# Order of the GpSimd work within a step of the expert phase, and the hand-over from the up-projection to the down-projection on VectorE

A Trainium2 kernel in raw Bass, reviewed for correctness before it was run.

## The reference

~~~python
import math
import jax, jax.numpy as jnp
from jax import lax
import numpy as np
D_MODEL = 1024
BATCH = 1
SEQ = 512
DEPTH = 1
CHUNK = 64
QUERY_BLOCK = 2 * CHUNK
SB_HEADS = 8
SB_HEAD_DIM = 64
SB_WIDTH = SB_HEADS * SB_HEAD_DIM
CONV_GROUPS = 8
CONV_WIDTH = D_MODEL // 2
CONV_K = 3
N_BRANCHES = 2
IN_WIDTH = 3 * SB_WIDTH + 3 * CONV_WIDTH + N_BRANCHES * D_MODEL
PEER_HEADS = 8
PEER_QUERY_DIM = 256
PEER_HALF = PEER_QUERY_DIM // 2
N_KEYS = 128
N_EXPERTS = N_KEYS * N_KEYS
PEER_TOPK = 16
PEER_TOKEN_BLOCK = 128
RMS_EPS = 1e-6
kernel_name = 'hybrid_stickbreak_shortconv_peer'
def rms_norm(x, gain):
    x32 = x.astype(jnp.float32)
    y = x32 * lax.rsqrt(jnp.mean(x32 * x32, axis=-1, keepdims=True) + RMS_EPS)
    return (y * gain.astype(jnp.float32)).astype(x.dtype)
def stick_breaking_attention(q, k, v):
    b, h, t, dh = q.shape
    n_blk = t // QUERY_BLOCK
    scale = dh ** -0.5
    k32 = k.astype(jnp.float32)
    v32 = v.astype(jnp.float32)
    q_blocks = q.reshape(b, h, n_blk, QUERY_BLOCK, dh).transpose(2, 0, 1, 3, 4)
    key_pos = jnp.arange(t)
    def one_block(args):
        q_blk, blk = args
        z = jnp.einsum('bhqd,bhkd->bhqk', q_blk.astype(jnp.float32), k32) * scale
        q_pos = blk * QUERY_BLOCK + jnp.arange(QUERY_BLOCK)
        mask = key_pos[None, :] < q_pos[:, None]
        log_1m_beta = jnp.where(mask, jax.nn.log_sigmoid(-z), 0.0)
        stick = lax.cumsum(log_1m_beta, axis=3, reverse=True) - log_1m_beta
        att = jnp.where(mask, jnp.exp(jax.nn.log_sigmoid(z) + stick), 0.0)
        return jnp.einsum('bhqk,bhkd->bhqd', att, v32)
    out = lax.map(one_block, (q_blocks, jnp.arange(n_blk)))
    return out.transpose(1, 2, 0, 3, 4).reshape(b, h, t, dh).astype(q.dtype)
def short_conv_mixer(b_gate, c_gate, u, conv_w, conv_b):
    z = c_gate * u
    y = lax.conv_general_dilated(
        z, conv_w.astype(z.dtype), window_strides=(1,), padding=[(CONV_K - 1, 0)],
        dimension_numbers=('NWC', 'WIO', 'NWC'), feature_group_count=CONV_WIDTH)
    return b_gate * (y + conv_b.astype(z.dtype))
def peer_ffn(x, w_q, sub_keys, expert_u, expert_v):
    b, t, d = x.shape
    n_blk = (b * t) // PEER_TOKEN_BLOCK
    x_blocks = x.reshape(n_blk, PEER_TOKEN_BLOCK, d)
    keys32 = sub_keys.astype(jnp.float32)
    def one_block(x_blk):
        n = x_blk.shape[0]
        q = (x_blk @ w_q).reshape(n, PEER_HEADS, 2, PEER_HALF).astype(jnp.float32)
        s = jnp.einsum('nhpc,hpkc->nhpk', q, keys32)
        top_s, top_i = lax.top_k(s, PEER_TOPK)
        cand_s = top_s[:, :, 0, :, None] + top_s[:, :, 1, None, :]
        cand_i = top_i[:, :, 0, :, None] * N_KEYS + top_i[:, :, 1, None, :]
        cand_s = cand_s.reshape(n, PEER_HEADS, PEER_TOPK * PEER_TOPK)
        cand_i = cand_i.reshape(n, PEER_HEADS, PEER_TOPK * PEER_TOPK)
        best_s, best_c = lax.top_k(cand_s, PEER_TOPK)
        expert_idx = jnp.take_along_axis(cand_i, best_c, axis=-1)
        gate = jax.nn.softmax(best_s, axis=-1)
        u_sel = expert_u[expert_idx]
        v_sel = expert_v[expert_idx]
        act = jax.nn.gelu(jnp.einsum('nhkd,nd->nhk', u_sel, x_blk).astype(jnp.float32), approximate=False)
        w = (gate * act).astype(v_sel.dtype)
        return jnp.einsum('nhk,nhkd->nd', w, v_sel)
    return lax.map(one_block, x_blocks).reshape(b, t, d).astype(x.dtype)
def hybrid_layer(x, norm_mix, w_in, conv_w, conv_b, w_branch_a, w_branch_b, w_out,
                 norm_ffn, w_q, sub_keys, expert_u, expert_v):
    b, t, _ = x.shape
    h = rms_norm(x, norm_mix)
    proj = h @ w_in
    o1 = SB_WIDTH
    o2 = 2 * SB_WIDTH
    o3 = 3 * SB_WIDTH
    o4 = o3 + CONV_WIDTH
    o5 = o4 + CONV_WIDTH
    o6 = o5 + CONV_WIDTH
    q, k, v, cb, cc, cu, gate_logits = jnp.split(proj, [o1, o2, o3, o4, o5, o6], axis=-1)
    def heads(a):
        return a.reshape(b, t, SB_HEADS, SB_HEAD_DIM).transpose(0, 2, 1, 3)
    att = stick_breaking_attention(heads(q), heads(k), heads(v))
    y_a = att.transpose(0, 2, 1, 3).reshape(b, t, SB_WIDTH) @ w_branch_a
    y_b = short_conv_mixer(cb, cc, cu, conv_w, conv_b) @ w_branch_b
    g = jax.nn.sigmoid(gate_logits.astype(jnp.float32)).reshape(b, t, N_BRANCHES, D_MODEL)
    merged = (g[:, :, 0, :] * y_a.astype(jnp.float32) + g[:, :, 1, :] * y_b.astype(jnp.float32)).astype(x.dtype)
    x = x + merged @ w_out
    x = x + peer_ffn(rms_norm(x, norm_ffn), w_q, sub_keys, expert_u, expert_v)
    return x
def setup_inputs(seed: int = 0) -> dict:
    key = jax.random.key(seed)
    ks = jax.random.split(key, 16)
    f32 = jnp.float32
    nrm = lambda k, shape, s: jax.random.normal(k, shape, f32) * s
    return {
        'x': nrm(ks[0], (BATCH, SEQ, D_MODEL), 1.0),
        'norm_mix': 1.0 + nrm(ks[1], (DEPTH, D_MODEL), 0.02),
        'w_in': nrm(ks[2], (DEPTH, D_MODEL, IN_WIDTH), D_MODEL ** -0.5),
        'conv_w': nrm(ks[3], (DEPTH, CONV_K, 1, CONV_WIDTH), CONV_K ** -0.5),
        'conv_b': nrm(ks[4], (DEPTH, CONV_WIDTH), 0.01),
        'w_branch_a': nrm(ks[5], (DEPTH, SB_WIDTH, D_MODEL), SB_WIDTH ** -0.5),
        'w_branch_b': nrm(ks[6], (DEPTH, CONV_WIDTH, D_MODEL), CONV_WIDTH ** -0.5),
        'w_out': nrm(ks[7], (DEPTH, D_MODEL, D_MODEL), D_MODEL ** -0.5),
        'norm_ffn': 1.0 + nrm(ks[8], (DEPTH, D_MODEL), 0.02),
        'w_q': nrm(ks[9], (DEPTH, D_MODEL, PEER_HEADS * PEER_QUERY_DIM), D_MODEL ** -0.5),
        'sub_keys': nrm(ks[10], (DEPTH, PEER_HEADS, 2, N_KEYS, PEER_HALF), PEER_HALF ** -0.5),
        'expert_u': nrm(ks[11], (DEPTH, N_EXPERTS, D_MODEL), D_MODEL ** -0.5),
        'expert_v': nrm(ks[12], (DEPTH, N_EXPERTS, D_MODEL), PEER_HEADS ** -0.5),
        'final_norm': 1.0 + nrm(ks[13], (D_MODEL,), 0.02),
    }
def reference(x, norm_mix, w_in, conv_w, conv_b, w_branch_a, w_branch_b, w_out,
              norm_ffn, w_q, sub_keys, expert_u, expert_v, final_norm):
    for layer in range(DEPTH):
        x = hybrid_layer(x, norm_mix[layer], w_in[layer], conv_w[layer], conv_b[layer],
                         w_branch_a[layer], w_branch_b[layer], w_out[layer],
                         norm_ffn[layer], w_q[layer], sub_keys[layer],
                         expert_u[layer], expert_v[layer])
    return rms_norm(x, final_norm)
_drawn_inputs = setup_inputs
def setup_inputs(seed=0):
    import zlib
    import numpy as np
    out = dict(_drawn_inputs(seed))
    spreads = {}
    factors = {'conv_b': 4.98, 'final_norm': 7.535, 'norm_ffn': 2.675}
    for name, (base, spread) in spreads.items():
        noise = np.random.default_rng([zlib.crc32(name.encode()), seed]).standard_normal(out[name].shape)
        drawn = base * np.exp(spread * noise) if base else spread * noise
        out[name] = __import__('jax').numpy.asarray(drawn.astype(out[name].dtype))
    for name, factor in factors.items():
        out[name] = (out[name] * factor).astype(out[name].dtype)
    return out
~~~

## The kernel before

This version deadlocked:

~~~text
DeadlockException: Deadlock detected!
simulate(): machine quiescent with 27 timeline(s) still parked — deadlock:
  core 0 I-3092: parked on DeviceAcquire { device: Engine { engine: PE, component: WAIT_STAGE }, role: OTHER, parts: DeviceParts { mask: 65535, mode: 0 } }
  core 0 I-3092: parked on SemWait { wait: SyncWait { sync_type: semaphore, id: 207, ant_name: Some("g_evac"), wait_mode: sem_ge_reg, wait_value: None, wait_reg: Some("PE_tmp_3089") }, receive_overhead_ns: 29 }
  core 0 I-3093: parked on DeviceAcquire { device: Engine { engine: PE, component: WAIT_STAGE }, role: OTHER, parts: DeviceParts { mask: 65535, mode: 0 } }
  core 0 I-3094: parked on DeviceAcquire { device: Engine { engine: PE, component: WAIT_STAGE }, role: OTHER, parts: DeviceParts { mask: 65535, mode: 0 } }
  core 0 I-3095: parked on DeviceAcquire { device: Engine { engine: PE, component: WAIT_STAGE }, role: OTHER, parts: DeviceParts { mask: 65535, mode: 0 } }
  core 0 I-3097: parked on DeviceAcquire { device: Engine { engine: PE, component: WAIT_STAGE }, role: OTHER, parts: DeviceParts { mask: 65535, mode: 0 } }
  core 0 I-4907: parked on SemWait { wait: SyncWait { sync_type: semaphore, id: 208, ant_name: Some("g_sum"), wait_mode: sem_ge_imm, wait_value: Some(9), wait_reg: None }, receive_overhead_ns: 4 }
  core 0 I-6720: parked on SemWait { wait: SyncWait { sync_type: semaphore, id: 189, ant_name: Some("hot_hi1"), wait_mode: sem_ge_imm, wait_value: Some(3), wait_reg: None }, receive_overhead_ns: 35 }
[cut]
~~~

Parts that the change does not touch are left out, as marked.

~~~python
from contextlib import ExitStack
import numpy as np
import concourse.bass as bass
from concourse import mybir
F = mybir.dt.float32
R = mybir.dt.float32r
U32 = mybir.dt.uint32
ALU = mybir.AluOpType
ACT = mybir.ActivationFunctionType
X = mybir.AxisListType.X
ds = bass.ds
P = 128
T = 512
D = 1024
NB = T // P
C = D // P
SBW = 512
CW = 512
HEADS = 8
PAIRS = HEADS // 2
HD = 64
CT = CW // P
KEYS = 128
LISTS = 16
TOPK = 16
EPS = 1e-6
NEG = -3.0e38
FAR = -1.0e30
KB = 1024
PRIMED = 1
# ... lines 31 to 34 left out
ROW = {0: 0, 1: 512, 3: 896, 2: 1024}
ZW = 1280
DB = NB - 1
DT = DB * P
SPARSE = NB - 1
SLOTS = HEADS * TOPK
STEPS = KEYS
RING, RING_D = 5, 7
# ... lines 43 to 47 left out
def mix_program(nc, sem, psum, m, a, acc, sT, const, u_raw, u_in, u_view, score, rank, gain, st):
# ... lines 49 to 90 left out
    S = {n: sem(n) for n in (
# ... lines 92 to 631 left out
def rank_stage(nc, sem, m, score):
# ... lines 633 to 640 left out
    EACH = 33
# ... lines 642 to 700 left out
ROUNDS = KEYS // G4 // 2
FIRST, EVERY = 12, 36
EACH_BLOCK = P // 8
BATCHES = DT // 8
def hot_step(k):
    return FIRST + EVERY * (k // EACH_BLOCK) + 2 * (k % EACH_BLOCK) + 2
HOT = {hot_step(k): k for k in range(BATCHES)}
SPREAD = {hot_step(k) + 2 + h: 2 * k + h for k in range(BATCHES) for h in range(2)}
GATHER = {hot_step(k) + 3 + h: 2 * k + h for k in range(BATCHES) for h in range(2)}
SEND = {hot_step(4 * q + 3) + 4: q for q in range(BATCHES // 4)}
PACE = ((8, 14, 6), (14, 38, 18), (38, 50, 15), (50, 74, 18), (74, 128, 71))
# ... lines 712 to 723 left out
PLAN = ring_plan()
def experts_program(nc, sem, psum, m, a, acc, sT, const, score, rank_of, gain, st, hd, gd, raw, u_in, u_view, out):
# ... lines 726 to 761 left out
    sums = [psum[:, i * T:(i + 1) * T] for i in range(2 * DB)]
    ut_full, ut_hi, ut_lo, u_mm, h_done, h_out, hot_ready, hot_hi, hot_lo, g_full = (
        [sem(f"{n}{i}") for i in range(2)] for n in (
            "ut_full", "ut_hi", "ut_lo", "u_mm", "h_done", "h_out", "hot_ready", "hot_hi", "hot_lo", "g_full"))
    S = {n: sem(n) for n in (
        "picks_f eq_hot eq_key found index_ready exp_in exp_out gate_norm sel_ready selT_full selT_in gate_split hot_eq "
# ... lines 768 to 771 left out
    Z = {n: sem("d_" + n) for n in "fn_in sum_full sq root vchain normed out var added".split()}
# ... lines 773 to 777 left out
    HALF = STEPS // 2
    ORDER = {SPARSE: 0, 0: 1, 1: 2, 2: 3}
    with nc.Block() as block:
        @block.sync
        def _(sp_):
            for free in (*ut_full, *u_mm, *h_done, *g_full, S["g_evac"], S["g_sum"], *v_lo, *w_lo):
                sp_.sem_inc(free, PRIMED)
            for free in (*h_out, S["g_out"]):
                sp_.sem_inc(free, PRIMED * 16)
            def load(r, buffers=range(4)):
                for s in buffers:
                    sp_.wait_ge(ut_full[s % 2], r * 2 + s // 2)
                    sp_.dma_start(raw[s][:].unsqueeze(1), uv[:, ds(r, 1), s, :]).then_inc(u_in[s], 16)
            def load_rows(s, at):
# ... lines 792 to 811 left out
            for s in range(2):
                sp_.wait_ge(ut_full[s], HALF + PRIMED)
            sp_.dma_start(fnorm[:], a["final_norm"].unsqueeze(0).broadcast_to([P, D])).then_inc(Z["fn_in"], 16)
            for s in range(2):
                sp_.wait_ge(h_out[s], (HALF + PRIMED) * 16)
            with sp_.Fori(1, ROUNDS) as r:
                for s in range(2):
# ... lines 819 to 828 left out
        def _(pe):
            def transposes(n, q=0):
# ... lines 831 to 833 left out
                for c in range(C):
                    last = nc.tensor.transpose(utp[s][:, c * P:(c + 1) * P], raw[n % 4][:, c * P:(c + 1) * P], ident[:])
                last.then_inc(ut_full[s], 1)
            def products(n, q=0):
                s = n % 2
# ... lines 839 to 853 left out
                last.then_inc(S["selT_full"], 1)
            def spread(x, q=0):
                s, half = x // 2 % 2, x % 2
                if half == 0:
                    pe.wait_ge(hot_ready[s], q + (x // 4 + 1))
                    pe.wait_ge(hot_hi[s], q + (x // 4 + 1))
                    pe.wait_ge(hot_lo[s], q + (x // 4 + 1))
                pe.wait_ge(S["g_evac"], q * 4 + (x + PRIMED))
                for n in range(4):
                    at = 4 * half + n
                    last = nc.tensor.matmul(gp[:, n * 2 * P:(n + 1) * 2 * P], hot[s][:, at, 0, :],
                                            hot[s][:, at, 1:3, :].rearrange("p g k -> p (g k)"), start=True, stop=True)
                last.then_inc(g_full[s], 1)
            transposes(0)
            with pe.Fori(0, FIRST // 4) as q:
                for n in range(4):
                    step(n, q)
            for b in range(DB):
                n0 = FIRST + EVERY * b
                step(n0)
                turn(b)
                for n in range(n0 + 1, n0 + 4):
                    step(n)
                with pe.Fori(0, 8) as q:
                    for n in range(4):
                        step(n0 + 4 + n, q)
                        spread(32 * b + n, q)
            for n in range(FIRST + EVERY * DB, STEPS - 1):
                step(n)
            products(STEPS - 1)
            def down(s, r, first=False, final=False):
                pe.wait_ge(v_lo[s], r + 1 + PRIMED)
                pe.wait_ge(w_lo[s], r + 1 + PRIMED)
                for k in range(2 * DB):
                    b, half = k // 2, k % 2
                    if first and k >= 4:
                        pe.wait_ge(h_done[k - 4], HALF + PRIMED)
                    for j in range(G4):
                        for n, (w, v) in enumerate(((wh, vh), (wh, vl), (wl, vh))):
                            last = nc.tensor.matmul(sums[k], w[s][:, j, b * P:(b + 1) * P],
                                                    v[s][:, j, half * T:(half + 1) * T],
                                                    start=(first and j == 0 and n == 0),
                                                    stop=(final and j == G4 - 1 and n == 2))
                    if final:
                        last.then_inc(Z["sum_full"], 1)
                if not final:
                    last.then_inc(mm_done[s], 1)
            pe.wait_ge(S["g_evac"], 2 * BATCHES + PRIMED)
            down(0, 0, first=True)
            down(1, 0)
            with pe.Fori(1, ROUNDS - 1) as r:
                for s in range(2):
                    down(s, r)
            down(0, ROUNDS - 1)
            down(1, ROUNDS - 1, final=True)
        @block.scalar
        def _(act):
            def high(n):
                s, r = n % 2, n // 2
                act.wait_ge(ut_full[s], r + 1 + PRIMED)
                act.wait_ge(u_mm[s], r + PRIMED)
                nc.scalar.activation(uh[s][:].rearrange("p c f -> p (c f)"), utp[s], ACT.Copy).then_inc(ut_hi[s], 1)
            def gelu(n):
                s, r = n % 2, n // 2
                act.wait_ge(u_mm[s], r + 1 + PRIMED)
                act.wait_ge(h_out[s], r * 16 + PRIMED * 16)
                nc.scalar.activation(hb[s][:], zb[s][:, 0:DT], ACT.Gelu).then_inc(h_done[s], 1)
                act.wait_ge(h_done[s], r + 1 + PRIMED)
                act.dma_start(hv[:, r:r + 1, s, :], hb[s][:].unsqueeze(1)).then_inc(h_out[s], 16)
            def floats(b):
                act.wait_ge(ranked, EACH * {SPARSE: 8, 1: 12, 2: 16}[b])
                at = slice(0, 2) if b == SPARSE else slice(b - 1, b)
                nc.scalar.activation(pick_f[:, at], picks[:, at, :, 2:4, :], ACT.Copy).then_inc(S["picks_f"], 1)
            def exps(*blocks):
                nc.scalar.preload_act_table_set("exp_and_others")
                for b in blocks:
                    gates = sel[:, ORDER[b] % 2, 2, :]
                    act.wait_ge(S["exp_in"], ORDER[b] + 1)
                    nc.scalar.activation(gates, gates, ACT.Exp).then_inc(S["exp_out"], 1)
                nc.scalar.preload_act_table_set("gelu_and_others")
            def keep(b):
                act.wait_ge(S["selT_full"], b + 1)
                nc.scalar.activation(selT[:, :, b * P:(b + 1) * P], gp[:, 0:2 * P].rearrange("p (q t) -> p q t", q=2),
                                     ACT.Copy).then_inc(S["selT_in"], 1)
            def hi(k):
                s = k % 2
                act.wait_ge(S["hot_eq"], k + 1)
                for n in range(8):
                    t = 8 * k + n
                    last = nc.scalar.activation(hot[s][:, n, 1, :], hot[s][:, n, 2, :].bitcast(F), ACT.Copy,
                                                scale=gate_hi[:, t:t + 1].bitcast(F))
                last.then_inc(hot_hi[s], 1)
            def evac(x):
                k, half = x // 2, x % 2
                act.wait_ge(g_full[k % 2], k // 2 * 2 + half + 1 + PRIMED)
                if x >= 2:
                    act.wait_ge(S["g_sum"], x - 1 + PRIMED)
                nc.scalar.activation(parts[half][:].rearrange("p n g k -> p (n g k)"), gp, ACT.Copy).then_inc(S["g_evac"], 1)
            def send(q):
                act.wait_ge(S["g_sum"], 8 * q + 8 + PRIMED)
                act.dma_start(gd[:, :, :].rearrange("b p x -> p b x")[:, q:q + 1, :],
                              grid[:].rearrange("p j n -> p (j n)").unsqueeze(1)).then_inc(S["g_out"], 16)
            def rows_hi(s, r):
                act.wait_ge(v_in[s], r * 16 + 16)
                nc.scalar.activation(vh[s][:], v_raw[s][:], ACT.Copy).then_inc(v_hi[s], 1)
            def weights_hi(s, r):
                act.wait_ge(w_f[s], r + 1)
                nc.scalar.activation(wh[s][:], dh[s][:], ACT.Copy).then_inc(w_hi[s], 1)
            high(0)
            for n in range(STEPS):
                if n + 1 < STEPS:
                    high(n + 1)
                if n in SEND:
                    send(SEND[n])
                if n in HOT:
                    hi(HOT[n])
                gelu(n)
                if n == 2:
                    floats(SPARSE)
                for b in (1, 2):
                    if n == FIRST + EVERY * b - 9:
                        floats(b)
                if n == 6:
                    exps(SPARSE, 0)
                for b in (1, 2):
                    if n == FIRST + EVERY * b - 4:
                        exps(b)
                if n in SPREAD:
                    evac(SPREAD[n])
                if n - FIRST in range(0, EVERY * DB, EVERY):
                    keep((n - FIRST) // EVERY)
                if n == STEPS - 4:
                    act.wait_ge(S["g_out"], (DT // 32 + PRIMED) * 16)
                    rows_hi(0, 0)
                if n == STEPS - 2:
                    weights_hi(0, 0)
            act.wait_ge(S["row_used"], SLOTS)
            nc.scalar.activation(dots[:], dots[:], ACT.Gelu).then_inc(S["dot_act"], 1)
            rows_hi(1, 0)
            weights_hi(1, 0)
            for r in range(1, ROUNDS):
                for s in range(2):
                    act.wait_ge(mm_done[s], r)
                    rows_hi(s, r)
                    weights_hi(s, r)
            def norm(n, b):
                nc.scalar.activation(psum[:, 6 * T:8 * T], acc[:, b, :], ACT.Square, accum_out=ss[:, b:b + 1]).then_inc(Z["sq"], 1)
                act.wait_ge(Z["var"], n + 1)
                nc.scalar.activation(rs[:, b:b + 1], var[:, b:b + 1], ACT.Sqrt).then_inc(Z["root"], 1)
            nc.scalar.preload_act_table_set("sqrt_and_others")
            act.wait_ge(S["row_used"], 2 * SLOTS)
            norm(0, SPARSE)
            for b in range(DB):
                act.wait_ge(Z["added"], 2 * b + 2)
                norm(b + 1, b)
        @block.gpsimd
        def _(pool):
            tables = a["expert_u"][0], a["expert_v"][0]
            def fetch(x):
                k, used, _ = PLAN[x]
                if used:
                    pool.wait_ge(S["row_used"], used)
                if k == 5:
                    pool.wait_ge(ut_full[1], HALF + PRIMED)
                nc.gpsimd.indirect_dma_start(
                    out=ring[k][:], out_offset=None, in_=tables[x // SLOTS],
                    in_offset=bass.IndirectOffsetOnAxis(ap=index[:, x % SLOTS:x % SLOTS + 1], axis=0),
                ).then_inc(row_in[k], 16)
            def keys(b, p):
                half, q = slice(p // 2 * 4, p // 2 * 4 + 4), p % 2
                pool.wait_ge(S["picks_f"], {SPARSE: 1, 0: 1, 1: 2, 2: 3}[b])
                pool.wait_ge(S["eq_hot"], ORDER[b] * 4 + p + 1)
                view = eq[p % 2][:].rearrange("p (h k) x -> p h k x", h=HEADS // 2)
                of = pick_f[:, 0 if b == SPARSE or b == 1 else 1, half, q, :].unsqueeze(2)
                nc.gpsimd.tensor_tensor(view, view, of.broadcast_to([P, HEADS // 2, TOPK, TOPK]), ALU.mult).then_inc(S["eq_key"], 1)
            def lo(k):
                s = k % 2
                pool.wait_ge(hot_hi[s], k // 2 + 1)
                low_ = hot[s][:, :, 2, :]
                nc.gpsimd.tensor_tensor(low_, low_.bitcast(F), gate_lo[:, 8 * k:8 * k + 8].unsqueeze(2).broadcast_to([P, 8, KEYS]),
                                        ALU.mult).then_inc(hot_lo[s], 1)
            def gather(x):
                n0 = x % 8 * 4
                pool.wait_ge(S["g_evac"], x + 1 + PRIMED)
                if x % 8 == 0 and x:
                    pool.wait_ge(S["g_out"], (x // 8 + PRIMED) * 16)
                nc.gpsimd.tensor_tensor(grid[:, :, n0:n0 + 4].rearrange("p k n -> p n k"), parts[x % 2][:, :, 0, :],
                                        parts[x % 2][:, :, 1, :], ALU.add).then_inc(S["g_sum"], 1)
            for n in range(STEPS):
                for b, n0 in ((SPARSE, 3), (0, 7), (1, FIRST + EVERY - 8), (2, FIRST + 2 * EVERY - 8)):
                    if n in (n0, n0 + 1):
                        keys(b, 2 * (n - n0))
                        keys(b, 2 * (n - n0) + 1)
                if n == 6:
                    pool.wait_ge(S["index_ready"], 1)
                    for x in range(RING):
                        fetch(x)
                elif n > 6:
                    for x in range(RING + rows_done(n - 2), RING + rows_done(n - 1)):
                        fetch(x)
                if n in HOT:
                    lo(HOT[n])
                if n in GATHER:
                    gather(GATHER[n])
            for x in range(RING + rows_done(126), 2 * SLOTS):
                fetch(x)
        @block.vector
        def _(dve):
            def low(n):
                s, r = n % 2, n // 2
                dve.wait_ge(ut_hi[s], r + 1)
                nc.vector.tensor_tensor(ul[s][:].rearrange("p c f -> p (c f)"), utp[s],
                                        uh[s][:].rearrange("p c f -> p (c f)").bitcast(F), ALU.subtract).then_inc(ut_lo[s], 1)
            def places(b, p):
                half, q = slice(p // 2 * 4, p // 2 * 4 + 4), p % 2
                of = picks[:, 0 if b == SPARSE or b == 1 else 1, half, q, :].unsqueeze(3)
                if p == 0:
                    dve.wait_ge(ranked, EACH * {SPARSE: 8, 0: 8, 1: 12, 2: 16}[b])
                if ORDER[b] * 4 + p >= 2:
                    dve.wait_ge(S["found"], ORDER[b] * 4 + p - 1)
                nc.vector.tensor_tensor(
                    eq[p % 2][:].rearrange("p (h k) x -> p h k x", h=HEADS // 2), of.broadcast_to([P, HEADS // 2, TOPK, TOPK]),
                    iota[:, 0:TOPK].unsqueeze(1).unsqueeze(1).broadcast_to([P, HEADS // 2, TOPK, TOPK]),
                    ALU.is_equal).then_inc(S["eq_hot"], 1)
            def found(b, p):
                half, q = slice(p // 2 * 64, p // 2 * 64 + 64), p % 2
                dve.wait_ge(S["eq_key"], ORDER[b] * 4 + p + 1)
                nc.vector.tensor_reduce(sel[:, ORDER[b] % 2, q, half], eq[p % 2][:], X, ALU.add).then_inc(S["found"], 1)
            def address():
                dve.wait_ge(S["found"], 4)
                nc.vector.scalar_tensor_tensor(index[:], sel[:, 0, 0, :], float(KEYS), sel[:, 0, 1, :], ALU.mult,
                                               ALU.add).then_inc(S["index_ready"], 1)
            def gate_in(b):
                gates = sel[:, ORDER[b] % 2, 2, :].rearrange("p (h k) -> p h k", h=HEADS)
                of = best[:, 0 if b == SPARSE or b == 1 else 1]
                nc.vector.tensor_tensor(gates, of, of[:, :, 0:1].broadcast_to([P, HEADS, TOPK]), ALU.subtract).then_inc(S["exp_in"], 1)
            def gate_out(b):
                n = ORDER[b]
                gates = sel[:, n % 2, 2, :].rearrange("p (h k) -> p h k", h=HEADS)
                dve.wait_ge(S["exp_out"], n + 1)
                nc.vector.tensor_reduce(total[:, 0, :], gates, X, ALU.add).then_inc(S["gate_norm"], 1)
                dve.wait_ge(S["gate_norm"], 2 * n + 1)
                nc.vector.reciprocal(total[:, 1, :], total[:, 0, :]).then_inc(S["gate_norm"], 1)
                dve.wait_ge(S["gate_norm"], 2 * n + 2)
                to = gate3[:].rearrange("p (h k) -> p h k", h=HEADS) if b == SPARSE else gates
                scaled = nc.vector.tensor_tensor(to, gates, total[:, 1, :].unsqueeze(2).broadcast_to([P, HEADS, TOPK]), ALU.mult)
                if b != SPARSE:
                    dve.wait_ge(S["found"], 4 * n + 4)
                    scaled.then_inc(S["sel_ready"], 1)
                else:
                    scaled.then_inc(S["weighed"], 1)
            def split_gates(b):
                cols = slice(b * P, (b + 1) * P)
                dve.wait_ge(S["selT_full"], b + 1)
                nc.vector.tensor_copy(gate_hi[:, cols], gp[:, T:T + P]).then_inc(S["gate_split"], 1)
                dve.wait_ge(S["gate_split"], 2 * b + 1)
                nc.vector.tensor_tensor(gate_lo[:, cols], gp[:, T:T + P], gate_hi[:, cols].bitcast(F), ALU.subtract).then_inc(S["gate_split"], 1)
                dve.wait_ge(S["gate_split"], 2 * b + 2)
                dve.wait_ge(S["selT_in"], b + 1)
            def one_hots(k):
                s, cols = k % 2, slice(8 * k, 8 * k + 8)
                keys_ = iota[:].unsqueeze(1).broadcast_to([P, 8, KEYS])
                dve.wait_ge(g_full[s], k // 2 * 2 + PRIMED)
                nc.vector.tensor_tensor(hot[s][:, :, 2, :], selT[:, 1, cols].unsqueeze(2).broadcast_to([P, 8, KEYS]), keys_,
                                        ALU.is_equal).then_inc(S["hot_eq"], 1)
                nc.vector.tensor_tensor(hot[s][:, :, 0, :], selT[:, 0, cols].unsqueeze(2).broadcast_to([P, 8, KEYS]), keys_,
                                        ALU.is_equal).then_inc(hot_ready[s], 1)
            def row(x):
                slot, _, uses = PLAN[x]
                at = ring[slot][:].rearrange("p (c f) -> p c f", c=C)
                k = x % SLOTS
                dve.wait_ge(row_in[slot], uses * 16)
                if x < SLOTS:
                    nc.vector.scalar_tensor_tensor(at, at, 1.0, x3, ALU.mult, ALU.mult,
                                                   accum_out=dots[:, k:k + 1]).then_inc(S["row_used"], 1)
                else:
                    if x > SLOTS:
                        dve.wait_ge(S["row_used"], x)
                    nc.vector.scalar_tensor_tensor(acc3, at, weight[:, k:k + 1], acc3, ALU.mult, ALU.add).then_inc(S["row_used"], 1)
            def rows_lo(s, r):
                dve.wait_ge(v_hi[s], r + 1)
                nc.vector.tensor_tensor(vl[s][:], v_raw[s][:], vh[s][:].bitcast(F), ALU.subtract).then_inc(v_lo[s], 1)
            def weights_lo(s, r):
                dve.wait_ge(w_hi[s], r + 1)
                nc.vector.tensor_tensor(wl[s][:], dh[s][:], wh[s][:].bitcast(F), ALU.subtract).then_inc(w_lo[s], 1)
            def weights(s, r):
                dve.wait_ge(dh_in[s], r * 16 + 16)
                dve.wait_ge(dg_in[s], r * 16 + 16)
                w = dh[s][:].rearrange("p j (b n) -> p j b n", n=32)
                nc.vector.tensor_tensor(w, w, dg[s][:].rearrange("p b j n -> p j b n"), ALU.mult).then_inc(w_f[s], 1)
            for n in range(STEPS):
                low(n)
                if n < 3:
                    for k in range(4 * n, 4 * n + 4):
                        rank(dve, HEADS - 1, k)
                elif n == 3:
                    nc.vector.scalar_tensor_tensor(x3, acc3, st[:, 3, SPARSE:SPARSE + 1], gain[:].rearrange("p (c f) -> p c f", c=C),
                                                   ALU.mult, ALU.mult).then_inc(S["x3_ready"], 1)
                    places(SPARSE, 0)
                    places(SPARSE, 1)
                elif n == 4:
                    for p in range(2):
                        found(SPARSE, p)
                        places(SPARSE, p + 2)
                    gate_in(SPARSE)
                    gate_in(0)
                elif n == 5:
                    found(SPARSE, 2)
                    found(SPARSE, 3)
                    dve.wait_ge(S["x3_ready"], 1)
                    address()
                elif n == 7:
                    places(0, 0)
                    places(0, 1)
                    gate_out(SPARSE)
                elif n == 8:
                    for p in range(2):
                        found(0, p)
                        places(0, p + 2)
                elif n == 9:
                    found(0, 2)
                    found(0, 3)
                    gate_out(0)
                for b in (1, 2):
                    t = n - (FIRST + EVERY * b - 34)
                    if 0 <= t < 24:
                        for i in range(2 * t, 2 * t + 2):
                            rank(dve, 4 + 4 * b + i // 12, i % 12)
                    elif t == 25:
                        gate_in(b)
                        places(b, 0)
                        places(b, 1)
                    elif t == 27:
                        for p in range(2):
                            found(b, p)
                            places(b, p + 2)
                    elif t == 29:
                        found(b, 2)
                        found(b, 3)
                    elif t == 32:
                        gate_out(b)
                if n - FIRST - 1 in range(0, EVERY * DB, EVERY):
                    split_gates((n - FIRST - 1) // EVERY)
                if n in HOT:
                    one_hots(HOT[n])
                for x in range(rows_done(n - 1), rows_done(n)):
                    row(x)
                if n == STEPS - 3:
                    weights(0, 0)
                if n == STEPS - 2:
                    rows_lo(0, 0)
            weights_lo(0, 0)
            for z in range(1, 2 * ROUNDS):
                weights(z % 2, z // 2)
                rows_lo(z % 2, z // 2)
                weights_lo(z % 2, z // 2)
                if z == 1:
                    dve.wait_ge(S["dot_act"], 1)
                    dve.wait_ge(S["weighed"], 1)
                    nc.vector.tensor_tensor(weight[:], dots[:], gate3[:], ALU.mult).then_inc(S["weighed"], 1)
                    dve.wait_ge(S["weighed"], 2)
                for x in range(rows_done(127 + z - 1), rows_done(127 + z)):
                    row(x)
            for x in range(rows_done(127 + 2 * ROUNDS - 1), 2 * SLOTS):
                row(x)
            done = [0]
            def chain(ins):
                done[0] += 1
                ins.then_inc(Z["vchain"], 1)
                dve.wait_ge(Z["vchain"], done[0])
            def norm_out(n, b):
                va, r, t = (x[:, b:b + 1] for x in (var, rs, tmp))
                dve.wait_ge(Z["sq"], n + 1)
                nc.vector.tensor_scalar(va, ss[:, b:b + 1], 1.0 / D, EPS, ALU.mult, ALU.add).then_inc(Z["var"], 1)
                dve.wait_ge(Z["root"], n + 1)
                chain(nc.vector.reciprocal(r, r))
                chain(nc.vector.tensor_tensor(t, r, r, ALU.mult))
                chain(nc.vector.tensor_tensor(t, t, va, ALU.mult))
                chain(nc.vector.tensor_scalar(t, t, -0.5, 1.5, ALU.mult, ALU.add))
                chain(nc.vector.tensor_tensor(r, r, t, ALU.mult))
                nc.vector.scalar_tensor_tensor(acc[:, b, :], acc[:, b, :], r, fnorm[:], ALU.mult,
                                               ALU.mult).then_inc(Z["normed"], 1)
            dve.wait_ge(Z["fn_in"], 16)
            norm_out(0, SPARSE)
            for k in range(2 * DB):
                if k % 2 == 0 and k:
                    norm_out(k // 2, k // 2 - 1)
                b, half = k // 2, k % 2
                dve.wait_ge(Z["sum_full"], k + 1)
                part = acc[:, b, half * T:(half + 1) * T]
                nc.vector.tensor_tensor(part, part, sums[k], ALU.add).then_inc(Z["added"], 1)
            norm_out(DB, DB - 1)
def layer(nc, a, out):
    ctx = ExitStack()
    with ctx:
        def sem(name):
            return ctx.enter_context(nc.semaphore(name))
        psum = ctx.enter_context(nc.psum_tensor("psum", [P, 8 * T], F))
        banks = [psum[:, i * T:(i + 1) * T] for i in range(8)]
        m = Map(nc, (nc.sbuf_base + 63) // 64 * 64)
        acc = m.put("acc", 0, [P, NB, D])
        sT = m.put("xTh", 16, [P, C, T], R), m.put("xTl", 32, [P, C, T], R)
        const = {n: m.put(n, 48 + i / 2, [P, P])
                 for i, n in enumerate(("ident", "iota", "tri", "ones", "causal", "gap"))}
        const["vecs"] = m.put("vecs", 51, [P, 32])
        score = m.put("score", 52, [P, NB, LISTS, KEYS])
        st = m.put("st", 198, [P, 5, NB])
        gain = m.put("gain", 203.75, [P, D])
        hd = nc.dram_tensor("expert_act", (P, KEYS, DT), F).ap()
        gd = nc.dram_tensor("expert_gate", (DT // 32, P, KEYS * 32), F).ap()
        u_raw = [m.put(f"u_raw{i}", kb, [P, D]) for i, kb in enumerate((100, 104, 136, 140))]
        u_in = [sem(f"u_in{i}") for i in range(4)]
        u_view = a["expert_u"][0].rearrange("(i j) d -> i j d", j=KEYS)
        rank_of = rank_stage(nc, sem, m, score)
        mix_program(nc, sem, banks, m, a, acc, sT, const, u_raw, u_in, u_view, score, rank_of[0], gain, st)
        experts_program(nc, sem, psum, m, a, acc, sT, const, score, rank_of, gain, st, hd, gd, u_raw, u_in, u_view, out)
_INS = ["x", "norm_mix", "w_in", "conv_w", "conv_b", "w_branch_a", "w_branch_b", "w_out", "norm_ffn", "w_q",
        "sub_keys", "expert_u", "expert_v", "final_norm"]
def kernel(**inputs):
    import concourse.bacc as _bacc
    from concourse.bass_utils import run_bass_kernel_spmd as _run
    nc = _bacc.Bacc("TRN2", target_bir_lowering=False, num_devices=1)
    arrays, a = {}, {}
    for name in _INS:
        x = np.ascontiguousarray(inputs[name])
        arrays[f"in_{name}"] = x
        a[name] = nc.dram_tensor(f"in_{name}", x.shape, mybir.dt.from_np(x.dtype), kind="ExternalInput").ap()
    out = nc.dram_tensor("out_0", (1, T, D), F, kind="ExternalOutput").ap()
    layer(nc, a, out)
    r = _run(nc, [arrays], core_ids=[0])
    return r.results[0]["out_0"]
~~~

## The change

The expert phase builds a dense gate grid from one-hot products while the up-projection streams over the 128 key columns. GpSimd adds the hi and lo halves of each evacuated product into `grid` and also scales the low one-hots. The change makes GpSimd take the addition first in a step, so that ScalarE can send a finished grid and go on to the next `hi`. It also makes VectorE wait for the last transposes before it writes the first low half of the down-projection rows.

~~~diff
--- before.py
+++ after.py
@@ -1050,12 +1050,12 @@
                         fetch(x)
                 elif n > 6:
                     for x in range(RING + rows_done(n - 2), RING + rows_done(n - 1)):
                         fetch(x)
+                if n in GATHER:
+                    gather(GATHER[n])
                 if n in HOT:
                     lo(HOT[n])
-                if n in GATHER:
-                    gather(GATHER[n])
             for x in range(RING + rows_done(126), 2 * SLOTS):
                 fetch(x)
         @block.vector
         def _(dve):
@@ -1200,8 +1200,9 @@
                     row(x)
                 if n == STEPS - 3:
                     weights(0, 0)
                 if n == STEPS - 2:
+                    dve.wait_ge(ut_full[1], HALF + PRIMED)
                     rows_lo(0, 0)
             weights_lo(0, 0)
             for z in range(1, 2 * ROUNDS):
                 weights(z % 2, z // 2)
~~~

## The check

The check is the build for the chip, then a run in the instruction-level simulator with its race detector on. The run must end, and the outputs must be finite and agree with the reference within bounds. The ways it can end:

A. it passes
B. a data race: two accesses to the same memory (SBUF, PSUM or DRAM) that nothing orders, a PSUM bank conflict among them
C. a semaphore race: a wait that different increments can meet, or an increment or clear that is not ordered with a wait and can change what the wait sees
D. deadlock or hang: instructions wait on each other for ever, whether the build finds the cycle, the simulator stops, or the run times out
E. NaN or inf turns up in an output or on the way
F. wrong values: finite, but they differ from the reference by more than the check allows
G. a read of memory that was never written or still holds another tile's data, or an access out of bounds
H. the build refuses the kernel: no space, an operand or instruction that the hardware rules do not allow, or a check of the builder such as low-precision accumulation
I. the chip stops the program with an error

## The review, before the run

**The deadlock before.** `hot_step(k)` is 14+2k in block 0. At step 24 ScalarE runs `send(0)`, which needs `g_sum >= 9`, so gathers 0 to 7. After it comes `hi(5)`. GpSimd ran `lo(5)` first, waiting `hot_hi[1] >= 3` from `hi(5)`, and only then `gather(7)`. The report's `g_sum` 9 and `hot_hi1` 3 are exactly this cycle.

**The new order.** In block 0, evac(x) is at ScalarE step 16+x and gather(x) at GpSimd step 17+x.
- Gather(7) at step 24 needs `g_evac >= 9`, which evac(7) gives at step 23. `send(0)` is released, then `hi(5)`, then `lo(5)`.
- For every q, `send(q)` and `gather(8q+7)` fall on one step and the gather needs only the previous ScalarE step. The last pair is at step 120.
- `gather(8)` at step 25 needs `g_out >= 32`, given by `send(0)` at 24.
- evac(x) needs gather(x-2), from GpSimd step 15+x.
- spread(x) needs `lo(x//2)`, two or three steps earlier, and evac(x-1).
- `one_hots(k)` needs spread(2k-3), one PE step earlier.
- GpSimd fetches of the first `SLOTS` rows need rows of the previous VectorE step or earlier; those rows need fetches from earlier GpSimd steps, since at most two rows run per step against five slots. No cycle remains.

**Block seams.** Spread 31 and evac 31 are at 47. `turn(1)`, gather(31), `send(3)` and `keep(1)` are at 48, `split_gates(1)` at 49, `one_hots(16)` at 50. Gather(31) needs only step 47. The first spread of a block follows `hot_ready`, hence both readers of `gp`. The wait inside `turn` is not shown.

**Buffers.**
- `hot[s]`: rewritten after `g_full[s] >= 2*(k//2)+1`, so after both halves of batch k-2. `lo` overwrites plane 2 only after `hot_hi`, so ScalarE has read it.
- `gp`: spread waits for the previous evac. `keep` and `split_gates` read different banks.
- `parts`: evac(x) waits `g_sum >= x`, so gather(x-2) has read the half.
- `grid`: the send follows eight gathers; the next group waits for that DMA's full 16.
- `selT`, `gate_hi` and `gate_lo` use separate columns per block.

**Semaphores.** g_full, g_evac, g_sum and ut_full start at 1, g_out at 16. `q + (x // 4 + 1)` and `q * 4 + (x + PRIMED)` count rightly for all 96 spreads. The grid DMAs are serialised through gather, so two never share an unfinished count.

**The added VectorE wait.** `ut_full[1] >= 65` means the transposes of step 127 have finished. PE issues them before `products(127)`, and they need nothing from VectorE beyond `low(126)`, already issued. The wait cannot hang. It orders the write of `vl[0]` after the last transpose reads. Step 126 is covered by `low(126)` through `ut_hi`; spread, evac and gather are covered because `rows_hi(0, 0)` follows the complete `g_out`.

**The tail.**
- ScalarE writes `wh[0]` at step 126 after `high(127)`, which carries the same transpose wait.
- The first `down` waits for all evacs. Its banks 4 and 5 also wait for the last gelus. `w_lo` follows `low(127)`.
- PACE sums to 128 rows, so `dots` is complete when ScalarE waits for `SLOTS`.

**Numerics.** Order and one wait change; the arithmetic does not. Hi and lo products are added in fp32.

**Least trust.** The hand-over at steps 124 to 127, where `vh[0]`, `vl[0]`, `wh[0]` and the late ring slots are written while the last up-projection steps still run. The previous run stopped near step 24, and the addresses and the SP loads there are not visible. An overlap with something `ut_full` does not cover would be a race.

Chances: A 66%, B 16%, C 2%, D 7%, E 1%, F 5%, G 2%, H 1%, I 0%.

Forecast: A

## The result

The version passed the check. It also gave the right result on a Trainium2 chip.

## Why

**The cycle that is gone.** The earlier run decides this point. Batch 5 falls on step `FIRST + 2 * 5 + 2` = 24, `send(0)` on `hot_step(3) + 4` = 24, and `gather(7)` on `hot_step(3) + 3 + 1` = 24.

In ScalarE code order, `send(0)` stands before `hi(5)`. It waits `g_sum >= 9`: one primed count and gathers 0 to 7. In the old GpSimd order, `lo(5)` stood before `gather(7)`. It waits `hot_hi[1] >= 3`, the increment of `hi(5)` after `hi(1)` and `hi(3)`.

So ScalarE waited for a gather behind `lo(5)`, and GpSimd waited for a `hi` behind `send(0)`. The report shows both: `g_sum` 9 and `hot_hi1` 3. PE's wait on `g_evac` follows, since `evac(8)` stands after `hi(5)` in ScalarE's step 24.

**Why the new order closes no other cycle.** `gather(x)` now comes before `lo` in its step, 17+x in block 0, and waits `g_evac >= x + 2`. That count comes from `evac(x)` in ScalarE step 16+x. The evac needs `spread(x)`, which needs `lo(x // 2)`, two or three GpSimd steps before the spread. Each of these waits points to an earlier step, except the evac's on its spread in the same step, and that spread's own waits are on earlier steps. Then `send(0)` passes, `hi(5)` runs, and `lo(5)` follows.

The margin is one step. With `SEND` at `hot_step(4 * q + 3) + 3`, `send(0)` would fall on step 23, ahead of `evac(7)` in ScalarE order. `gather(7)` needs that evac and the send needs that gather, so the kernel would hang again (not run).

**Buffers around the moved call.**
- `parts`: `evac(x)` waits `g_sum >= x`, so gathers up to x-2 have read that half. One count less would let it overwrite a half still being read (not run).
- `grid`: `gather(8)` waits `g_out >= 32`, which is the primed 16 plus all 16 of the first send. The DMA page of the Trainium skill says only the full count proves a transfer complete. The wait also keeps two sends from sharing an unfinished count.
- `hot[s]`: `one_hots(k)` waits `g_full[s] >= k // 2 * 2 + 1`, so both products of batch k-2 have read it. `lo` overwrites plane 2 only after `hot_hi`, so ScalarE has already read that plane.
- `gp`: each spread waits for the previous evac through `q * 4 + (x + PRIMED)`.

The moved call and `lo` touch different tiles, so their exchange alters no value.

**The added wait.** Before `rows_lo(0, 0)`, VectorE already follows the transposes of step 126, through `low(126)` and `ut_hi[0]`. Through `v_hi` it also follows `rows_hi(0, 0)`. ScalarE issues that in step 124, after `high(125)`. In the code shown, none of these covers the transposes of step 127.

`ut_full[1] >= HALF + PRIMED` is 65: one primed count and 64 odd steps. It orders the write of `vl[0]` after those last transposes. It did not hang in the run; PE must issue them ahead of `products(127)`, though the waits inside `transposes` are left out. The fetch into ring slot 5 uses the same wait.

**Not settled.** The old run stopped near step 24, so no run shows the hand-over without the added wait. The address of `vl` and the body of `turn` are left out. Whether `vl[0]` shares bytes with what the last transposes read is therefore unknown, and so is whether the wait was needed. That the reorder alone would pass is not run.

## On a chip

This version also gave the right result on a chip, which does not settle other timings. The DMA page of the Trainium skill says a transfer's engines finish independently, so completion order can vary; for `grid`, the full-count waits on `g_out`, seen in the code, protect against that.

## The review in hindsight

The forecast was right. The deciding step was "GpSimd ran `lo(5)` first, waiting `hot_hi[1] >= 3` from `hi(5)`, and only then `gather(7)`", set beside `send(0)` ahead of `hi(5)` on ScalarE. Matching both counts to the report fixed the old cycle to one step.

The review then checked the new order for cycles instead of stopping there. It placed spread, evac, gather, send and the one-hot writes on step numbers, and did so again at the block seam at steps 47 to 50. The numbers hold: `hot_step(15) + 4` is 48, and the gather it needs waits for `evac(31)`, at step 47.

On the added wait it argued that the count can be reached and that `low(126)` covers only the step before. It left the tail's addresses open, as they had to be, and put the largest share of its remaining doubt on a race there. No race was found in the run. The code shown contradicts none of the steps it wrote down.

## What to carry to other kernels

When two in-order engines exchange work in both directions within one step, write each engine's calls in code order and check that neither engine waits for the other ahead of the call that the other needs before it can meet that wait. Put numbers on the step, the primed count and the needed count, and match them to the parked waits in a deadlock report. After moving a call, repeat the check for its new neighbours and for block seams. A run that stopped early proves nothing about later phases, so trace their hand-overs separately.
